# A change to a kernel

A Trainium2 kernel in raw Bass. Each change is traced through the code before it is run; then its result is given, and at the end why.

## The inputs

From the reference program:

~~~python
D_MODEL = 1024
BATCH = 1
SEQ = 256
DEPTH = 1
DEC_BATCH = 8
DEC_SEQ = 1
PAST_LEN = 256
PAGE_SIZE = 128
HEAD_DIM = 64
N_HEADS = D_MODEL // HEAD_DIM
ATTN_WIDTH = N_HEADS * HEAD_DIM
ROT_DIM = HEAD_DIM // 4
ROPE_THETA = 500000.0
MOBA_BLOCK = 256
MOBA_TOPK = 3
Q_CHUNK = 64
SSM_HEAD_DIM = 64
SSM_WIDTH = D_MODEL
SSM_HEADS = SSM_WIDTH // SSM_HEAD_DIM
SSM_GROUPS = 2
D_STATE = 128
CONV_W = 4
SSD_CHUNK = 128
CONV_DIM = SSM_WIDTH + 2 * SSM_GROUPS * D_STATE
MIX_WIDTH = ATTN_WIDTH + SSM_WIDTH
IN_COLS = 3 * ATTN_WIDTH + SSM_WIDTH + CONV_DIM + SSM_HEADS
PEER_HEADS = 8
PEER_NKEYS = 128
PEER_EXPERTS = PEER_NKEYS * PEER_NKEYS
PEER_QDIM = 256
PEER_TOPK = 16
PEER_CHUNK = 256
EPS = 1e-6
NEG_INF = -1e30
kernel_name = 'hybrid_moba_ssd_peer_step'
~~~

The reference program's inputs, by name, type and shape:

~~~text
x_prompt: float32 [1, 256, 1024]
x_sample: float32 [8, 1, 1024]
cache_k: float32 [1, 20, 128, 16, 64]
cache_v: float32 [1, 20, 128, 16, 64]
page_table: int32 [8, 2]
state_conv: float32 [1, 8, 3, 1536]
state_ssm: float32 [1, 8, 16, 64, 128]
g_mix: float32 [1, 1024]
w_in: float32 [1, 1024, 5648]
conv_w: float32 [1, 4, 1536]
conv_b: float32 [1, 1536]
dt_bias: float32 [1, 16]
a_log: float32 [1, 16]
d_skip: float32 [1, 16]
g_attn: float32 [1, 1024]
g_ssd: float32 [1, 1024]
w_out: float32 [1, 2048, 1024]
g_ffn: float32 [1, 1024]
peer_wq: float32 [1, 1024, 2048]
peer_keys: float32 [1, 8, 2, 128, 128]
peer_u: float32 [1, 16384, 1024]
peer_v: float32 [1, 16384, 1024]
g_final: float32 [1024]
~~~

## The kernel

This version passes the check below. Parts that the changes do not touch are left out, as marked.

~~~python
import math
from contextlib import ExitStack
import numpy as np
import concourse.bass as bass
from concourse import mybir
ALU = mybir.AluOpType
ACT = mybir.ActivationFunctionType
F32 = mybir.dt.float32
F32R = mybir.dt.float32r
BF16 = mybir.dt.bfloat16
U32 = mybir.dt.uint32
I32 = mybir.dt.int32
AX_X = mybir.AxisListType.X
P = 128
D = 1024
KD = D // P
TP = 256
NB = 8
NT = TP + NB
TT = TP // P
TILES = TT + 1
HD = 64
NH = 16
# ... lines 24 to 29 left out
CONV_CH = 12
# ... lines 31 to 33 left out
PROJ = 4 * KD + CONV_CH
MIXC = 2 * KD
PH = 8
NKEY = 128
TOPK = 16
RING = 4
HS, NS = 4, 6
# ... lines 41 to 44 left out
N_IN, N_OUT, N_Q = PROJ, KD * MIXC // KD, 2 * PH
# ... lines 46 to 50 left out
PIECE = 4 * P
RAW = 8
HL = 4
# ... lines 54 to 69 left out
(P_GMIX, P_CW, P_CB, P_DSK, P_GAT, P_GSSD, P_GFFN, P_GFIN, P_DTB, P_ALOG) = np.cumsum(
    [0, KD, CONV_CH * CONV_W, CONV_CH, KD, KD, KD, KD, KD, 1]).tolist()
P_ALL = P_ALOG + 1
# ... lines 73 to 99 left out
def build(nc, t):
    ctx = ExitStack()
    with ctx:
        def sb(name, shape, dt=F32, where=ctx):
            return where.enter_context(nc.sbuf_tensor(name, shape, dt))
        def ps(name, where, shape=(P, 512)):
            return where.enter_context(nc.psum_tensor(name, list(shape), F32))
# ... lines 107 to 122 left out
        par = sb("par", [P, P_ALL])
# ... lines 124 to 134 left out
            def link(*ins):
                for x in ins:
                    x.then_inc(s, 1)
                n[0] += len(ins)
                eng.wait_ge(s, n[0])
# ... lines 140 to 142 left out
            def link(*ins):
                for x in ins:
                    x.then_inc(s, 1)
                n[0] += len(ins)
                eng.wait_ge(s, base + n[0])
# ... lines 148 to 156 left out
        mix = sb("mix", [P, MIXC, NT], where=st)
# ... lines 158 to 179 left out
        with ExitStack() as early:
# ... lines 181 to 183 left out
            rstd = sb("rstd", [P, 2, NT], where=early)
        wo = sb("wo", [P, HL, 2, PIECE], F32R, where=st)
# ... lines 186 to 216 left out
        dtw = part(att[0:NH], 0, 6, NT)
# ... lines 218 to 235 left out
        tmp6, fe6 = part(flath, 3 * NB * P, KD, NB), part(flath, 3 * NB * P + KD * NB, KD, 2, NB)
        def mix_half(x, k):
            if x == 0:
                return mixr[:, k]
            return mixs[:, k - KD // 2] if KD // 2 <= k < KD else mixr[:, MIXC + k if k < KD else MIXC + k - KD // 2]
        pj = [ps(f"pj{i}", st) for i in range(2)]
        hd = [ps(f"hd{i}", st) for i in range(2)]
        swb, bcp, xbp, yb = ps("swb", st), ps("bcp", st), ps("xbp", st), ps("yb", st)
        o6_bank = [(bcp, xbp), (swb, yb)]
        out_bank = [pj[0], pj[1], bcp, xbp, swb, yb, hd[1], hd[0]]
# ... lines 246 to 256 left out
        squared, summed, var1, root1, normed, pj_copied = map(sem, ("squared", "summed", "var1", "root1", "normed", "pj_copied"))
        dt_ready, dt_a, dt_b, dt_c, dt_d, dec_in, dd_exp, te_in, te_out, acs_ready, tok_ready, tok_copied = map(sem, (
# ... lines 259 to 263 left out
        hs_full = [sem(f"hs_full{s}") for s in range(HS)]
        hs_out = [sem(f"hs_out{s}") for s in range(HS)]
# ... lines 266 to 274 left out
        (unit_used, picked, zeroed, q_spread, qk6_ready, own_ready, own_copied, max6, exp6, sel6_in, pt6_ready, pts_ready, cleared6, diffs6, rates6, fe_ready, spread6,
         v6_ready, v6_masked, att_s) = map(sem, (
             "unit_used", "picked", "zeroed", "q_spread", "qk6_ready", "own_ready", "own_copied", "max6", "exp6", "sel6_in",
             "pt6_ready", "pts_ready", "cleared6", "diffs6", "rates6", "fe_ready", "spread6", "v6_ready", "v6_masked", "att_s"))
        sq_c, pre_p, pre_l, pre1, xg_done, early_out = map(sem, ("sq_c", "pre_p", "pre_l", "pre1", "xg_done", "early_out"))
        sums_read, o_hi, o_lo, o_used, mix_hi, mix_lo = map(sem, (
            "sums_read", "out_hi", "out_lo", "out_used", "mix_hi", "mix_lo"))
# ... lines 282 to 286 left out
        c_own = sem("c_own")
        HALF = NB // 4
        CT = [CONV_CH - 4 + n for n in range(4)] + list(range(KD))
        def mixer_sync(sp):
            for n in range(4):
                sp.dma_start(res[:, 2 * n:2 * n + 2], t["x"][:, 2 * n:2 * n + 2]).then_inc(x_in[n], 16)
            def tile(i):
                s = i % RING
                sp.wait_ge(ring_used[s], i // RING + 1)
                sp.dma_start(ring[:, s], t["w_ring"][i].rearrange("p (a b) -> p a b", a=KD)).then_inc(ring_full[s], 16)
            def out_tile(i):
                sp.wait_ge(o_lo, 2 * (i - N_IN - RING) + 2)
                sp.dma_start(ring[:, i % RING], t["w_ring"][i].rearrange("p (a b) -> p a b", a=KD)).then_inc(ring_full[i % RING], 16)
            def state(c):
                s = c % HS
                if c >= HS:
                    sp.wait_ge(hs_out[s], 16 * (c // HS))
                    sp.wait_ge(ys_done, c - HS + 1)
                sp.dma_start(hs[:, s], t["state_ssm"][:, c]).then_inc(hs_full[s], 16)
            def state_out(c):
                sp.wait_ge(st_done, c + 1)
                sp.dma_start(t["ssm_s"][:, c], hs[:, c % HS]).then_inc(hs_out[c % HS], 16)
# ... lines 309 to 320 left out
            def values(n):
                q, m, g = n // (2 * NPG), n // NPG % 2, n % NPG
                if n == 1:
                    sp.wait_ge(ys_done, KD - 1)
                    for s in (1, 2):
                        sp.wait_ge(hs_out[s], 16 * (KD // HS))
                elif n == 2:
                    sp.wait_ge(pj_copied, N_IN)
# ... lines 329 to 335 left out
            for i in range(CONV_CH):
# ... lines 337 to 340 left out
                if 4 <= i < 4 + HS:
                    state(i - 4)
            sp.wait_ge(acs_kept, 16)
            def decay_rows(c):
# ... lines 345 to 347 left out
                sp.dma_start(bcx[:].rearrange("p j n -> p (j n)"), t["acs_rows"].rearrange("(c j) n -> c (j n)", j=2)[c:c + 1].broadcast_to([P, 2 * TP])
                             ).then_inc(bcx_in, 16)
            decay_rows(0)
            for c in range(KD):
                for n in range(4):
                    tile(CONV_CH + 4 * c + n)
# ... lines 354 to 357 left out
                    if n == 3 and 2 <= c < KD - HS + 2:
                        state(c - 2 + HS)
                    if c == 1:
                        if n == 0:
                            sp.wait_ge(ptab_in, 16)
                            sp.wait_ge(bc_kept, 16)
                            sp.wait_ge(silu_done, CONV_CH)
# ... lines 365 to 378 left out
            tile(N_IN)
            values(2)
            tile(N_IN + 1)
            values(4)
            for i in range(N_IN + 2, N_IN + RING):
# ... lines 384 to 388 left out
            for i in range(N_IN + RING, N_IN + RING + 2):
                out_tile(i)
            for j in range(SIDE):
                sp.dma_start(sel6[j * SPAN:j * SPAN + NH], t["sel"]).then_inc(sel6_in, 16)
            sp.wait_ge(qk_ready, 2 * KD)
            store(sp, t["k_out"], proj[:, K0:K0 + KD])
            sp.wait_ge(pj_copied, N_IN)
# ... lines 396 to 398 left out
            sp.sem_inc(early_over, 1)
            for i in range(N_IN + RING + 2, N_IN + N_OUT + RING):
                out_tile(i)
            for s in range(HS):
                sp.wait_ge(hs_out[s], 16 * (KD // HS))
            sp.wait_ge(out_done, 16 * outs[0])
            mixer_outs.append(outs[0])
# ... lines 406 to 412 stand in the diff
            pool.wait_ge(xdt_done, 1)
            for c in range(KD):
                s, g = c % HS, c * GROUPS // KD
                pool.wait_ge(bc_in, 16)
                pool.wait_ge(st_done, c)
                for h in range(HALF, NB + HALF, HALF):
                    b = slice(h - HALF, h)
                    fed_in = nc.gpsimd.tensor_tensor(up[:, b], bcb[:, 0, g, b], xdt[:, c, b].unsqueeze(2).broadcast_to([P, HALF, P]),
# ... lines 421 to 424 left out
                for h in range(HALF, NB + HALF, HALF):
                    b = slice(h - HALF, h)
                    sums = nc.gpsimd.tensor_tensor(hs[:, s, b], hs[:, s, b], up[:, b], ALU.add)
# ... lines 428 to 439 left out
            for c in range(KD - 1):
# ... lines 441 to 444 left out
                nc.gpsimd.tensor_tensor(to, mix[:, c, 0:TP], mix[:, c, 0:TP], ALU.mult).then_inc(sq_c, 1)
                if c:
# ... lines 447 to 449 left out
                    nc.gpsimd.tensor_tensor(sq_att[:, 0, 0:TP], sq_att[:, 0, 0:TP], to, ALU.add).then_inc(pre_p, 1)
            values(3)
            for n in range(2 * N_OUT):
# ... lines 453 to 456 left out
                pool.wait_ge(o_hi, n + 1)
                nc.gpsimd.tensor_tensor(wo[:, n % HL, 1], raw_o[:, n % RAW], wo[:, n % HL, 0].bitcast(F32), ALU.subtract
                                        ).then_inc(o_lo, 1)
        def mixer_tensor(pe):
            opened(pe, *ring_used)
            def tile(i):
                s = i % RING
                pe.wait_ge(ring_full[s], 16 * (i // RING) + 16)
                if i >= 2:
                    pe.wait_ge(pj_copied, i - 1)
                for k in range(KD):
                    if i == 0:
                        pe.wait_ge(xg_done, k + 1)
                    if i == 2 and k % 4 == 0:
                        pe.wait_ge(normed, k // 4 + 1)
                    mm = nc.tensor.matmul(pj[i % 2][:, 0:NT], ring[:, s, k], (xg if i < 2 else xn)[:, k], start=(k == 0), stop=(k == KD - 1))
                mm.then_inc(ring_used[s], 1)
            pe.wait_ge(picked, 2)
            flat = pick[:].rearrange("p c h -> p (c h)")
            for n in range(18):
                nc.tensor.matmul(yb[:, 0:P], flat, flat, start=True, stop=True)
            tile(0)
# ... lines 479 to 484 stand in the diff
            mm.then_inc(dt_ready, 1)
            def scores(c):
                if c == 0:
                    pe.wait_ge(bc_copied, 1)
                else:
                    pe.wait_ge(o_copied, 2 * c)
                pe.wait_ge(pj_copied, CONV_CH + 4 * c + 3)
                pe.wait_ge(qk_ready, 2 * c + 2)
                for j in range(2):
                    nc.tensor.transpose(hd[j][:, 3 * P:4 * P], proj[:, V0 + c, j * P:(j + 1) * P], ident)
                for q0, q1, k1, at in ((0, P, P, 0), (P, TP, TP, P)):
                    for j in range(2):
                        r = slice(j * HD, (j + 1) * HD)
                        mm = nc.tensor.matmul(hd[j][:, at:at + k1], proj[r, Q0 + c, q0:q1], proj[r, K0 + c, 0:k1], start=True, stop=True)
                        if q0:
                            mm.then_inc(s_ready, 1)
            def turn_probs(c):
                for j in range(2):
                    pe.wait_ge(p_ready, 2 * c + j + 1)
                    for n in range(3):
                        mm = nc.tensor.transpose(hd[j][:, n * P:(n + 1) * P], sc[:, j, n * P:(n + 1) * P], ident)
                    mm.then_inc(p_turned, 1)
            def attend(c):
                for n, (k, at) in enumerate(((0, 0), (0, P), (1, P))):
                    for j in range(2):
# ... lines 510 to 512 left out
                        mm = nc.tensor.matmul(hd[j][r, at:at + P], vtok[:, k, r], pt[:, j, n * P:(n + 1) * P],
# ... lines 514 to 531 left out
            def mixed(c):
                if c == 0:
                    pe.wait_ge(cleared6, 2)
                else:
                    pe.wait_ge(y_done, c)
                pe.wait_ge(w_ready, c + 1)
                pe.wait_ge(h0_copied, c + 1)
                for n, k in enumerate((0, 1, 1)):
                    for j in range(2):
                        r, at = slice(j * HD, (j + 1) * HD), j * TP + k * P
# ... lines 542 to 548 stand in the diff
                    for k in range(TT):
                        for j, src in enumerate((acs, dth, dtw[:, 4])):
                            at = (k * 3 + j) * NH
                            mm = nc.tensor.transpose(yb[:, at:at + NH], src[:, k * P:(k + 1) * P], cst[0:NH, C_ID:C_ID + NH])
                    mm.then_inc(tok_ready, 1)
                    pe.wait_ge(sel_in, 16)
                    pe.wait_ge(dd_exp, 1)
                    for c in range(KD):
# ... lines 557 to 559 left out
                if i == 7:
# ... lines 561 to 569 left out
                    pe.wait_ge(dt_a, 1)
                    for n, at in enumerate((B0, B0 + 1, C0, C0 + 1)):
                        mm = nc.tensor.transpose(hd[0][0:NB, n * P:(n + 1) * P], proj[:, at, TP:NT], ident)
                    mm.then_inc(bc_ready, 1)
            def key_unit(u):
# ... lines 575 to 579 left out
                for x in range(2):
                    c = 2 * cc + x
                    for j in range(SIDE):
                        mm = nc.tensor.matmul(part((swb, bcp)[q][j * SPAN:j * SPAN + NH], 0, NPG, P),
                                              q6w[:, x, q * SIDE + j, NH - 2 - 2 * c:2 * NH - 2 - 2 * c],
                                              key_slots[:, s, j, :, x], start=(c == 0), stop=(c == KD - 1))
                mm.then_inc(unit_used, 1)
            for c in range(KD):
                tile(CONV_CH + 4 * c)
                expand(c)
                tile(CONV_CH + 4 * c + 1)
                if c:
                    turn_probs(c - 1)
                tile(CONV_CH + 4 * c + 2)
# ... lines 594 to 599 left out
                tile(CONV_CH + 4 * c + 3)
# ... lines 601 to 605 left out
            def turn_sample_probs():
                pe.wait_ge(exp6, NQ)
                pe.wait_ge(pj_copied, N_IN - 1)
# ... lines 609 to 612 left out
            def value_unit(n):
# ... lines 614 to 617 left out
                for j in range(SIDE):
                    mm = nc.tensor.matmul(o6_bank[q][m][j * SPAN:j * SPAN + NH], pt6[:, q, g, j * SPAN:j * SPAN + NH],
# ... lines 620 to 623 left out
            pe.wait_ge(pj_copied, N_IN)
            for c in range(KD):
                for j in range(SIDE):
                    mm = nc.tensor.matmul(pj[1][j * SPAN:j * SPAN + NH, OWN:OWN + NQ], pick[:, c], qk6[:, c, j::SIDE],
                                          start=(c == 0), stop=(c == KD - 1))
            mm.then_inc(own_ready, 1)
            def group_sums(n):
                pe.wait_ge(sq_s, n + 1)
                for k in range(4):
                    of = sq1[:, k] if n else sq0[:, k] if k < 3 else mix[:, KD - 1]
# ... lines 634 to 645 left out
            def out_first(d):
                for a in range(2):
                    pe.wait_ge(mix_hi, a + 1)
                    pe.wait_ge(o_hi, a + 1)
                    for m in range(2):
                        if m == 1:
                            pe.wait_ge(o_lo, a + 1)
                        for k in range(4):
                            nc.tensor.matmul(out_bank[d][:, 0:NT], wo[:, a, m, k * P:(k + 1) * P], mix_half(0, KD + 4 * a + k),
                                             start=(a + m + k == 0), stop=False)
                for a in range(2):
                    pe.wait_ge(mix_lo, a + 1)
                    for k in range(4):
                        mm = nc.tensor.matmul(out_bank[d][:, 0:NT], wo[:, a, 0, k * P:(k + 1) * P], mix_half(1, KD + 4 * a + k),
                                              start=False, stop=False)
                    mm.then_inc(o_used, 1)
            def out_half(i, d, half, start, stop, rows=(0, 1)):
                for a in rows:
                    n = 2 * (i - N_IN) + a
                    if half:
                        pe.wait_ge(mix_lo, a + 1)
                    pe.wait_ge(o_hi, n + 1)
                    for kind, (m, x) in enumerate(((0, 0), (0, 1), (1, 0))):
                        if m == 1:
                            pe.wait_ge(o_lo, n + 1)
                        for k in range(4):
                            mm = nc.tensor.matmul(out_bank[d][:, 0:NT], wo[:, n % HL, m, k * P:(k + 1) * P],
# ... lines 673 to 678 stand in the diff
                    at = c * NB + q * SIDE
                    mm = nc.tensor.matmul(hd[1][:, at:at + SIDE], v6[:, q, c * P:(c + 1) * P], row_of, start=True, stop=True)
                mm.then_inc(v6_ready, 1)
            def spread_rates():
                pe.wait_ge(fe_ready, 2 * NQ)
                pe.wait_ge(sel6_in, 16 * SIDE)
                for c in range(KD):
                    at = KD * NB + c * 2 * NB
                    mm = nc.tensor.matmul(hd[1][:, at:at + 2 * NB], sel6[:, c], fe[:].rearrange("p a b -> p (a b)"), start=True, stop=True)
                mm.then_inc(spread6, 1)
            def late_sums():
                pe.wait_ge(var_p, 1)
                pe.wait_ge(pre_l, 1)
                nc.tensor.matmul(hd[0][:, 0:NB], ones, rr[:, 3, 0:NB], start=True, stop=True).then_inc(sum_l, 1)
            pe.sem_inc(early_over, 1)
            pe.wait_ge(pj_copied, N_IN)
# ... lines 695 to 697 left out
            out_half(N_IN + 1, 1, 1, True, False)
# ... lines 699 to 702 left out
            out_half(N_IN + 2, 2, 1, True, False)
# ... lines 704 to 706 left out
            nc.tensor.matmul(hd[0][:, 0:TP], ones, sq_att[:, 0, 0:TP], start=True, stop=False)
            nc.tensor.matmul(hd[0][:, 0:TP], ones, sq_att[:, KD - 1, 0:TP], start=False, stop=True).then_inc(sum_p, 1)
            value_unit(6)
            out_half(N_IN + 3, 3, 1, True, False, (0,))
            value_unit(7)
            values(0)
            out_half(N_IN + 3, 3, 1, False, False, (1,))
            values(1)
            out_half(N_IN + 4, 4, 1, True, False)
            spread_rates()
            out_half(N_IN + 5, 5, 1, True, False)
# ... lines 718 to 725 stand in the diff
            out_half(N_IN + 14, 7, 1, True, False)
            out_half(N_IN + 15, 7, 0, False, True)
        def mixer_scalar(act):
            act.dma_start(par[:], t["par"]).then_inc(par_in, 16)
            for n in range(4):
                act.wait_ge(x_in[n], 16)
                if n == 2:
# ... lines 733 to 738 left out
            nc.scalar.activation(rstd[:, 0], rstd[:, 0], ACT.Sqrt).then_inc(root1, 1)
            def copy(i):
                at = CT[i] if i < CONV_CH else (Q0, K0, V0, Z0)[(i - CONV_CH) % 4] + (i - CONV_CH) // 4
                act.wait_ge(ring_used[i % RING], i // RING + 2)
                nc.scalar.copy(proj[:, at, :], pj[i % 2][:, 0:NT]).then_inc(pj_copied, 1)
            def silu(i):
                act.wait_ge(conv_done, i + 1)
                nc.scalar.activation(proj[:, CT[i], 0:TP], cv[:, i % 2], ACT.Silu, bias=par[:, P_CB + CT[i]:P_CB + CT[i] + 1]
                                     ).then_inc(silu_done, 1)
            def silu_samples(n):
                act.wait_ge(convs_done, n + 1)
                a, b = ((KD, CONV_CH), (0, KD))[n]
# ... lines 751 to 766 left out
            def probs_out(c):
                for j in range(2):
                    act.wait_ge(p_turned, 2 * c + j + 1)
                    nc.scalar.copy(pt[:, j], hd[j][:, 0:3 * P]).then_inc(pt_copied, 1)
            def attended(c):
                for j in range(2):
                    r = slice(j * HD, (j + 1) * HD)
                    act.wait_ge(o_ready, 2 * c + j + 1)
                    nc.scalar.copy(mix[r, c, 0:TP], hd[j][r, 0:TP]).then_inc(o_copied, 1)
            def copied_early(i):
# ... lines 777 to 786 stand in the diff
            act.wait_ge(dec_in, 2)
            nc.scalar.activation(dd[:, 0], dd[:, 0], ACT.Exp).then_inc(dd_exp, 1)
            act.wait_ge(te_in, TT)
            nc.scalar.activation(dtw[:, 1, 0:TP], dtw[:, 0, 0:TP], ACT.Exp).then_inc(te_out, 1)
            copy(3)
            silu(0)
            silu(1)
            copy(4)
# ... lines 795 to 799 left out
            for i in range(6, CONV_CH):
                if i == 8:
# ... lines 802 to 804 left out
                    nc.scalar.copy(brow.rearrange("b a n -> b (a n)"), hd[0][0:NB]).then_inc(bc_copied, 1)
                    act.wait_ge(bc_copied, 1)
                    act.dma_start(t["bc_rows"].rearrange("a b n -> b a n"), brow).then_inc(bc_kept, 16)
                if i == 10:
                    act.wait_ge(bc_kept, 16)
                    act.wait_ge(dd_done, 1)
                    act.dma_start(wide, t["bc_rows"].rearrange("(o a) b n -> o (a b n)", o=1).broadcast_to([P, 2 * GROUPS * NB * P])
# ... lines 812 to 814 left out
            silu(CONV_CH - 1)
            silu_samples(1)
            def decay_state(c):
                s = c % HS
                act.wait_ge(hs_full[s], 16 * (c // HS) + 16)
# ... lines 820 to 829 left out
            def spread(c):
# ... lines 831 to 835 left out
                for j in range(2):
                    r = slice(j * HD, (j + 1) * HD)
                    nc.scalar.copy(q6w[r, c % 2, :, NH - 2 + j], proj[r, Q0 + c, TP:NT]).then_inc(q_spread, 1)
            def gates(n):
                act.wait_ge(pj_copied, CONV_CH + 16 * n + 16)
                k = slice(Z0 + 4 * n, Z0 + 4 * n + 4)
                nc.scalar.activation(proj[:, k], proj[:, k], ACT.Silu).then_inc(z_done, 1)
            def squares(n):
                act.wait_ge(gated, n + 1)
                if n == 0:
                    act.wait_ge(st_done, KD)
                    nc.scalar.activation(sq0, mix[:, KD:KD + 3], ACT.Square)
                    nc.scalar.activation(mix[:, KD - 1], mix[:, KD + 3], ACT.Square).then_inc(sq_s, 1)
                else:
                    nc.scalar.activation(sq1, mix[:, KD + 4:MIXC], ACT.Square).then_inc(sq_s, 1)
            for c in range(KD):
                if c:
                    exps(c - 1)
                copy(CONV_CH + 4 * c)
# ... lines 855 to 857 left out
                copy(CONV_CH + 4 * c + 1)
# ... lines 859 to 861 left out
                copy(CONV_CH + 4 * c + 2)
# ... lines 863 to 869 left out
                copy(CONV_CH + 4 * c + 3)
                if c < KD - 1:
                    decay_state(c + 1)
            def sample_exps(b):
                act.wait_ge(hs_out[0], 16 * (KD // HS))
# ... lines 875 to 877 left out
            def out_high(first, end):
                for n in range(first, end):
                    s = n // 2 % RING
                    act.wait_ge(ring_full[s], 16 * ((N_IN + n // 2) // RING) + 16)
                    if n >= HL:
                        act.wait_ge(o_used, n - HL + 1)
                    nc.scalar.copy(wo[:, n % HL, 0], raw_o[:, n % RAW]).then_inc(o_hi, 1)
# ... lines 885 to 892 left out
            act.wait_ge(hs_out[0], 16 * (KD // HS))
# ... lines 894 to 900 left out
            for n in range(2):
                act.wait_ge(mixed_s, 4 * n + 4)
                nc.scalar.copy(mixr[:, KD + 4 * n:KD + 4 * n + 4], mix[:, KD + 4 * n:KD + 4 * n + 4]).then_inc(mix_hi, 1)
# ... lines 904 to 912 left out
            nc.scalar.activation(sq_att[:, KD - 1, 0:TP], mix[:, KD - 1, 0:TP], ACT.Square).then_inc(sq_p, 1)
# ... lines 914 to 917 left out
            for n in range(2):
                act.wait_ge(mixed_p, 4 * n + 4)
                nc.scalar.copy(mixr[:, 4 * n:4 * n + 4, 0:TP], mix[:, 4 * n:4 * n + 4, 0:TP]).then_inc(mix_hi, 1)
            out_high(10, 12)
            act.wait_ge(att_s, 1)
            nc.scalar.activation(sq_att[:, :, TP:NT], mix[:, 0:KD, TP:NT], ACT.Square).then_inc(sq_l, 1)
# ... lines 924 to 928 left out
            nc.scalar.copy(mixr[:, 0:KD, TP:NT], mix[:, 0:KD, TP:NT]).then_inc(mix_hi, 1)
            out_high(16, 2 * N_OUT)
        def mixer_vector(dve):
# ... lines 932 to 937 left out
            def link(*ins):
                for x in ins:
                    n = mark(x)
                dve.wait_ge(own, n)
            link(nc.vector.memset(pick[:], 0.0))
            for j in range(2):
                nc.vector.memset(pick[j * HD:(j + 1) * HD].rearrange("p c h -> p (c h)")[:, j::NH + 2], 1.0).then_inc(picked, 1)
            dve.wait_ge(par_in, 16)
            for n in range(4):
                dve.wait_ge(x_in[n], 16)
                for k in (2 * n, 2 * n + 1):
                    nc.vector.tensor_scalar(xg[:, k], res[:, k], par[:, P_GMIX + k:P_GMIX + k + 1], None, ALU.mult).then_inc(xg_done, 1)
                if n:
                    dve.wait_ge(squared, n + 1)
                    link(nc.vector.tensor_tensor(sq[:, 0:2], sq[:, 0:2], sq[:, 2 * n:2 * n + 2], ALU.add))
            nc.vector.tensor_tensor(sq[:, 0], sq[:, 0], sq[:, 1], ALU.add).then_inc(pre1, 1)
            dve.wait_ge(summed, 1)
            link(nc.vector.tensor_scalar(rstd[:, 1], hd[0][:, 0:NT], 1.0 / D, EPS, ALU.mult, ALU.add))
            nc.vector.reciprocal(rstd[:, 0], rstd[:, 1]).then_inc(var1, 1)
            dve.wait_ge(root1, 1)
            def evict_early(i):
                dve.wait_ge(ring_used[i], 2)
                nc.vector.tensor_tensor(proj[:, CT[i]], pj[i][:, 0:NT], rstd[:, 0], ALU.mult).then_inc(early_out, 1)
            evict_early(0)
            def conv(i):
                c = CT[i]
                to = cv[:, i % 2]
                cw = [par[:, P_CW + c * CONV_W + j:P_CW + c * CONV_W + j + 1] for j in range(CONV_W)]
# ... lines 966 to 969 left out
                for j in (1, 2):
                    link(nc.vector.scalar_tensor_tensor(out=to[:, j:TP], in0=proj[:, c, 0:TP - j], scalar=cw[3 - j],
                                                        in1=to[:, j:TP], op0=ALU.mult, op1=ALU.add))
                nc.vector.tensor_copy(tail_p[:, c], proj[:, c, TP - 3:TP])
                nc.vector.scalar_tensor_tensor(out=to[:, 3:TP], in0=proj[:, c, 0:TP - 3], scalar=cw[0],
                                               in1=to[:, 3:TP], op0=ALU.mult, op1=ALU.add).then_inc(conv_done, 1)
            def conv_samples(n):
                a, b = ((KD, CONV_CH), (0, KD))[n]
                dve.wait_ge(old_in, 16)
                link(nc.vector.tensor_copy(conv_s[:, a:b, :, 0:CONV_W - 1], old_s[:, a:b]),
                     nc.vector.tensor_copy(conv_s[:, a:b, :, 3], proj[:, a:b, TP:NT]))
                nc.vector.tensor_copy(tail_s[:, a:b], conv_s[:, a:b, :, 1:CONV_W])
                cwb = par[:, P_CW + a * CONV_W:P_CW + b * CONV_W].rearrange("p (c w) -> p c w", w=CONV_W).unsqueeze(2).broadcast_to(
                    [P, b - a, NB, CONV_W])
                link(nc.vector.tensor_tensor(cs4[:, a:b], conv_s[:, a:b], cwb, ALU.mult))
# ... lines 985 to 1001 stand in the diff
            link(nc.vector.tensor_scalar(w, u, 1.0, None, ALU.subtract))
            link(nc.vector.tensor_tensor(w, e, w, ALU.subtract), nc.vector.reciprocal(q, u))
            link(nc.vector.tensor_tensor(w, w, q, ALU.mult))
            conv(1)
            dve.wait_ge(dt_d, 1)
            link(nc.vector.tensor_tensor(w, w, ab, ALU.add))
            link(nc.vector.scalar_tensor_tensor(out=dth[:], in0=x, scalar=0.0, in1=w, op0=ALU.max, op1=ALU.add))
            link(nc.vector.tensor_scalar(u, dth[:], par[0:NH, P_ALOG:P_ALOG + 1], -1.0, ALU.mult, ALU.mult),
# ... lines 1010 to 1012 left out
            for k in range(TT):
                link(nc.vector.tensor_tensor_scan(acs[:, k * P:(k + 1) * P], u[:, k * P:(k + 1) * P],
                                                  q[:, k * P:(k + 1) * P], 0.0, ALU.add, ALU.add))
# ... lines 1016 to 1021 left out
            nc.vector.tensor_tensor(w[:, 0:TP], ab[:, 0:TP], dth[:, 0:TP], ALU.mult).then_inc(acs_ready, 1)
# ... lines 1023 to 1028 left out
            nc.vector.tensor_copy(tokh[:].rearrange("p k j h -> p (k j h)"), yb[:, 0:TT * 3 * NH]).then_inc(tok_copied, 1)
# ... lines 1030 to 1038 left out
            for k in range(TT):
                at = k * GROUPS * P
                nc.vector.tensor_tensor(cb[:, k], bcp[:, at:at + GROUPS * P].rearrange("p (g t) -> p g t", g=GROUPS),
                                        cmask.unsqueeze(1).broadcast_to([P, GROUPS, P]), ALU.mult).then_inc(cb_copied, 1)
# ... lines 1043 to 1046 left out
            for i in range(8, CONV_CH):
                conv(i)
            conv_samples(1)
            def ssd_in(c):
# ... lines 1051 to 1053 left out
                for k in range(TT):
                    te = tokh[:, k, 2, 2 * c:2 * c + 2].unsqueeze(2).broadcast_to([P, 2, HD])
# ... lines 1056 to 1075 left out
            def ssd_state(c):
                dve.wait_ge(h0_copied, c + 1)
                for j in range(2):
                    f = slice(j * HD, (j + 1) * HD)
                    ins = nc.vector.scalar_tensor_tensor(out=h1[:, c, f], in0=h0[:, f], scalar=eb[:, j, P - 1:P],
                                                         in1=xbp[:, TP + P + j * HD:TP + P + (j + 1) * HD],
                                                         op0=ALU.mult, op1=ALU.add)
                ins.then_inc(h1_done, 1)
            def ssd_out(c):
                dve.wait_ge(y_ready, c + 1)
                for j in range(2):
                    r = slice(j * HD, (j + 1) * HD)
                    ins = nc.vector.scalar_tensor_tensor(out=mix[r, c + KD, 0:TP], in0=proj[r, c + X0, 0:TP],
                                                         scalar=par[r, P_DSK + c:P_DSK + c + 1], in1=yb[r, j * TP:(j + 1) * TP],
                                                         op0=ALU.mult, op1=ALU.add)
                ins.then_inc(y_done, 1)
            def sample_out(c):
# ... lines 1093 to 1095 left out
                link(nc.vector.tensor_tensor(u5[:], hs[:, c % HS], bcb[:, 1, g], ALU.mult))
                link(nc.vector.tensor_reduce(mix[:, c + KD, TP:NT], u5[:], AX_X, ALU.add))
                nc.vector.scalar_tensor_tensor(out=mix[:, c + KD, TP:NT], in0=proj[:, c + X0, TP:NT],
                                               scalar=par[:, P_DSK + c:P_DSK + c + 1], in1=mix[:, c + KD, TP:NT],
                                               op0=ALU.mult, op1=ALU.add).then_inc(ys_done, 1)
            def rope(c, n):
                at = (Q0, K0)[n] + c
                dve.wait_ge(pj_copied, CONV_CH + 4 * c + n + 1)
# ... lines 1104 to 1110 left out
                nc.vector.tensor_tensor(proj[:, at, :], tmp[:, 0], tmp[:, 1], ALU.add).then_inc(qk_ready, 1)
            def gate(n):
# ... lines 1113 to 1116 left out
                nc.vector.tensor_tensor(mix[:, k], mix[:, k], proj[:, Z0 + 4 * n:Z0 + 4 * n + 4], ALU.mult).then_inc(gated, 1)
            def masked(c):
                at = []
                for j in range(2):
                    dve.wait_ge(s_ready, 2 * c + j + 1)
                    at.append(mark(nc.vector.tensor_tensor(sc[:, j], hd[j][:, 0:3 * P], amask, ALU.add)))
# ... lines 1123 to 1127 left out
                for j in range(2):
                    nc.vector.tensor_copy(vtok[:, j], hd[j][:, 3 * P:4 * P])
# ... lines 1130 to 1168 left out
            def sample_factors():
                dve.wait_ge(rates6, 1)
                link(nc.vector.tensor_tensor(s6[:, 7], s6[:, 2], s6[:, 4], ALU.mult))
                link(nc.vector.tensor_tensor(s6[:, 7], s6[:, 7], s6[:, 5], ALU.add))
# ... lines 1173 to 1178 left out
            def ssd_scaled(n):
                dve.wait_ge(root_s, n + 1)
                for k in range(4 * n, 4 * n + 4):
                    nc.vector.scalar_tensor_tensor(out=mix[:, KD + k], in0=mix[:, KD + k], scalar=par[:, P_GSSD + k:P_GSSD + k + 1],
                                                   in1=tmp[:, n], op0=ALU.mult, op1=ALU.mult).then_inc(mixed_s, 1)
            dve.wait_ge(qk_ready, 2 * KD)
            for n in range(GROUPS):
                dve.wait_ge(sum_s, n + 1)
                nc.vector.tensor_scalar(tmp[:, n], sum_bank[n][:, 0:NT], GROUPS / D, EPS, ALU.mult, ALU.add).then_inc(sums_read, 1)
# ... lines 1188 to 1192 left out
            def mix_low(at, n, to, cols):
                dve.wait_ge(mix_hi, at)
                k = slice(4 * n, 4 * n + 4)
                return nc.vector.tensor_tensor(to[:, :, cols], mix[:, k, cols], mixr[:, k, cols].bitcast(F32), ALU.subtract)
            lows = [mixr[:, MIXC:MIXC + 4], mixs, mixr[:, MIXC + 4:MIXC + 8], mixr[:, MIXC + 8:MIXC + 12]]
            for n in (2, 3):
                mix_low(n - 1, n, lows[n], slice(0, NT)).then_inc(mix_lo, 1)
            def values_kept(q):
                dve.wait_ge(unit_used, KU + 2 * NPG * (q + 1))
                dve.wait_ge(hs_out[1 + q], 16 * (KD // HS))
                for m, bank in enumerate(o6_bank[q]):
                    nc.vector.tensor_tensor(part(v6[:, q], m * 4 * P, NH // 2, HD), part(bank, 0, NH // 2, HD),
                                            head_of[:, m * NH // 2:(m + 1) * NH // 2].unsqueeze(2).broadcast_to([P, NH // 2, HD]),
# ... lines 1206 to 1213 left out
            link(nc.vector.tensor_scalar(rr[:, 0, 0:TP], hd[0][:, 0:TP], 1.0 / D, EPS, ALU.mult, ALU.add))
# ... lines 1215 to 1217 left out
            for k in range(KD):
                nc.vector.scalar_tensor_tensor(out=mix[:, k, 0:TP], in0=mix[:, k, 0:TP], scalar=par[:, P_GAT + k:P_GAT + k + 1],
                                               in1=rr[:, 0, 0:TP], op0=ALU.mult, op1=ALU.mult).then_inc(mixed_p, 1)
            for n in (0, 1):
                mix_low(n + 3, n, lows[n], slice(0, TP)).then_inc(mix_lo, 1)
            dve.wait_ge(spread6, 1)
            dve.wait_ge(hs_out[3], 16 * (KD // HS))
            link(nc.vector.tensor_copy(fe6, part(hd[1], KD * NB, KD, 2, NB)))
            dve.wait_ge(v6_ready, NQ)
            link(nc.vector.tensor_tensor(o6[:], proj[:, V0:V0 + KD, TP:NT], fe6[:, :, 1], ALU.mult),
                 nc.vector.tensor_tensor(tmp6, part(hd[1], 0, KD, NB), fe6[:, :, 0], ALU.mult))
# ... lines 1229 to 1241 stand in the diff
            dve.wait_ge(mixed_l, 1)
            for n in (0, 1):
                mix_low(5, n, lows[n], slice(TP, NT)).then_inc(mix_lo, 1)
        st.close()
        for x in passing:
            nc.release_semaphore(passing[x])
        N_U = NPIECE // 2
        MT = TT * P
        LATE = NKEY - R0
        with ExitStack() as s8:
            split = sb("split", [P, 2, KD, NT], F32R, where=s8)
            acts = sb("acts", [P, NKEY, TP], where=s8)
            hl = sb("hl", [P, HL, 2, PIECE], F32R, where=s8)
# ... lines 1255 to 1294 left out
            ab = view(2, TT, PH + 1, TOPK).bitcast(U32)
# ... lines 1296 to 1331 left out
            base, freed = (N_IN + N_OUT) // RING, N_IN // RING
            order = [("q", 0), ("q", 1), ("s", 0), ("q", 2), ("s", 1), ("q", 3), ("s", 2), ("s", 3)]
            with nc.Block() as block:
                @block.sync
                def _(sp):
                    mixer_sync(sp)
                    sp.dma_start(keyt, t["keys"]).then_inc(keys_in, 16)
                    for i in range(RING, N_Q):
# ... lines 1340 to 1344 left out
                        sp.dma_start(ring[:, s], t["w_ring"][N_IN + N_OUT + i].rearrange("p (a b) -> p a b", a=KD)).then_inc(ring_full[s], 16)
# ... lines 1346 to 1352 left out
                    def stream(first, end):
                        with sp.Fori(first, end) as i:
# ... lines 1355 to 1380 left out
                    for b in range(NB):
# ... lines 1382 to 1387 left out
                        sp.dma_start(xb[:, b % 2], t["x_rows"][b:b + 1].broadcast_to([P, D])).then_inc(x_in8[b % 2], 16)
# ... lines 1389 to 1628 left out
                def _(act):
# ... lines 1630 to 1633 left out
                    def high(piece):
                        r = piece % RAW
                        act.wait_ge(raw_full[r], 16 * (piece // RAW) + 16)
                        if piece >= HL:
                            act.wait_ge(used, piece - HL + 1)
                        nc.scalar.copy(hl[:, r % HL, 0], raw[:, r]).then_inc(hi_done, 1)
                    for k in range(KD):
                        nc.scalar.activation(sq8[:, k], res[:, k], ACT.Square).then_inc(sq8_done, 1)
                    def q_high(n):
                        t = RING + n // 2
                        act.wait_ge(ring_full[t % RING], 16 * (base + t // RING) + 16)
                        if n >= HL:
                            act.wait_ge(q_used, n - HL + 1)
                        nc.scalar.copy(hl[:, n % HL, 0], raw[:, n % RAW]).then_inc(q_hi, 1)
# ... lines 1648 to 1756 left out
                def _(dve):
                    mixer_vector(dve)
                    for d in range(KD):
                        i = 7 + d if d < 7 else 2 * d + 1
                        dve.wait_ge(o_used, 2 * i + 2)
                        nc.vector.tensor_tensor(res[:, d, :], res[:, d, :], out_bank[d][:, 0:NT], ALU.add).then_inc(res_done, 1)
# ... lines 1763 to 1771 left out
                    for n in range(BR):
                        w = BW // BR
                        nc.vector.tensor_scalar(bkey[:, n, 0:w], iota[:, 0:w], float(n * w), None, ALU.add).then_inc(cleared, 1)
# ... lines 1775 to 1778 left out
                    nc.vector.tensor_tensor(sq8[:, 0], sq8[:, 0], sq8[:, 1], ALU.add).then_inc(pre8, 1)
# ... lines 1780 to 1857 left out
                    nc.vector.scalar_tensor_tensor(out=eidx[:], in0=ig[:, 0, TP:NT], scalar=float(P), in1=ig[:, 1, TP:NT],
                                                   op0=ALU.mult, op1=ALU.add).then_inc(eidx_done, 1)
# ... lines 1860 to 1897 left out
                    def low(g, n):
                        r = LO_V[n]
                        dve.wait_ge(hi_done, g * RAW + (N_U + r + 1))
                        nc.vector.tensor_tensor(hl[:, r % HL, 1], raw[:, r], hl[:, r % HL, 0].bitcast(F32), ALU.subtract).then_inc(lo_dve, 1)
                    def dot(b):
# ... lines 1903 to 1905 left out
                        nc.vector.tensor_reduce(hdot[:, 0, b:b + 1], prod, AX_X, ALU.add).then_inc(dot_done, 1)
# ... lines 1907 to 1953 left out
def kernel(**inputs):
# ... lines 1955 to 1968 left out
    par = np.zeros((P, P_ALL), np.float32)
# ... lines 1970 to 2020 left out
~~~

## The check

Each version is built for the chip and then run in the instruction-level simulator with its race detector on. The run must end, and the outputs must be finite and agree with the reference within bounds. A version can fail by a data race, a semaphore race, a deadlock, NaN or inf, wrong values, a read of memory that it has not written, or a refusal by the build. The simulator fills memory that was never written with NaN and refuses most reads of bytes that still belong to an earlier tile.

## Change 1, to the kernel above

~~~diff
--- before.py
+++ after.py
@@ -406,7 +406,7 @@
             sp.wait_ge(mixed_l, 1)
             sp.wait_ge(reopened, 1)
         def mixer_gpsimd(pool):
-            pool.wait_ge(normed, 2)
+            pool.wait_ge(dt_a, 1)
             pool.wait_ge(early_out, 2)
             nc.gpsimd.memset(q6w.rearrange("p a b n -> p (a b n)"), 0.0).then_inc(zeroed, 1)
             pool.wait_ge(dds_done, 1)
@@ -479,6 +479,7 @@
             pe.wait_ge(cst_in, 16)
             pe.wait_ge(pre1, 1)
             nc.tensor.matmul(hd[0][:, 0:NT], ones, sq[:, 0], start=True, stop=True).then_inc(summed, 1)
+            tile(1)
             pe.wait_ge(wdt_in, 16)
             for k in range(KD):
                 mm = nc.tensor.matmul(hd[1][0:NH, 0:NT], wdt[:, k], xg[:, k], start=(k == 0), stop=(k == KD - 1))
@@ -542,7 +543,7 @@
                         mm = nc.tensor.matmul(yb[r, at:at + P], h0[:, r] if n == 2 else xtok[:, k, r],
                                               cs[:, j] if n == 2 else wgt[:, j, k * P:(k + 1) * P], start=(n < 2), stop=(n != 1))
                 mm.then_inc(y_ready, 1)
-            for i in range(1, CONV_CH):
+            for i in range(2, CONV_CH):
                 tile(i)
                 if i == 6:
                     pe.wait_ge(acs_ready, 1)
@@ -673,6 +674,22 @@
                                                   mix_half(x, half * KD + 4 * a + k),
                                                   start=(start and a + kind + k == 0), stop=(stop and a + kind + k == 6))
                     mm.then_inc(o_used, 1)
+            def out_closed(i, d):
+                first = 2 * (i - N_IN)
+                for a in range(2):
+                    pe.wait_ge(o_hi, first + a + 1)
+                    for m in range(2):
+                        if m == 1:
+                            pe.wait_ge(o_lo, first + a + 1)
+                        for k in range(4):
+                            nc.tensor.matmul(out_bank[d][:, 0:NT], wo[:, (first + a) % HL, m, k * P:(k + 1) * P], mix_half(0, 4 * a + k),
+                                             start=False, stop=False)
+                for a in range(2):
+                    pe.wait_ge(mix_lo, 5 + a)
+                    for k in range(4):
+                        mm = nc.tensor.matmul(out_bank[d][:, 0:NT], wo[:, (first + a) % HL, 0, k * P:(k + 1) * P], mix_half(1, 4 * a + k),
+                                              start=False, stop=(a + k == 4))
+                    mm.then_inc(o_used, 1)
             def values(q):
                 pe.wait_ge(v6_masked, 2 * q + 2)
                 for c in range(KD):
@@ -718,8 +735,9 @@
             late_sums()
             pe.wait_ge(att_s, 1)
             out_half(N_IN + 6, 6, 1, True, False)
-            pe.wait_ge(mix_lo, 6)
-            for d in range(6):
+            pe.wait_ge(mix_hi, 5)
+            out_closed(N_IN + 7, 0)
+            for d in range(1, 6):
                 out_half(N_IN + 7 + d, d, 0, False, True)
             out_half(N_IN + 13, 6, 0, False, True)
             pe.wait_ge(var_l, 1)
@@ -777,10 +795,10 @@
                 act.wait_ge(early_out, i + 1)
                 act.sem_inc(pj_copied, 1)
             copied_early(0)
+            copied_early(1)
             act.wait_ge(dt_a, 1)
             nc.scalar.activation(dtw[:, 2], dtw[:, 1], ACT.Exp, scale=-1.0).then_inc(dt_b, 1)
             nc.scalar.activation(par[0:NH, P_ALOG:P_ALOG + 1], par[0:NH, P_ALOG:P_ALOG + 1], ACT.Exp).then_inc(dt_b, 1)
-            copied_early(1)
             act.wait_ge(dt_c, 1)
             nc.scalar.activation(dtw[:, 1], dtw[:, 3], ACT.Ln).then_inc(dt_d, 1)
             copy(2)
@@ -985,17 +1003,17 @@
                 link(nc.vector.tensor_reduce(cvs[:, a:b], cs4[:, a:b], AX_X, ALU.add))
                 nc.vector.tensor_tensor(cvs[:, a:b], cvs[:, a:b], par[:, P_CB + a:P_CB + b].unsqueeze(2).broadcast_to([P, b - a, NB]),
                                         ALU.add).then_inc(convs_done, 1)
-            x, ab, e, u, w, q = (dtw[:, j] for j in range(6))
-            dve.wait_ge(dt_ready, 1)
-            link(nc.vector.tensor_tensor(x, hd[1][0:NH, 0:NT], rstd[0:NH, 0], ALU.mult))
-            link(nc.vector.tensor_scalar(x, x, par[0:NH, P_DTB:P_DTB + 1], None, ALU.add))
-            nc.vector.scalar_tensor_tensor(out=ab, in0=x, scalar=-1.0, in1=x, op0=ALU.mult, op1=ALU.max).then_inc(dt_a, 1)
             for half in range(2):
                 k = slice(half * KD // 2, (half + 1) * KD // 2)
                 nc.vector.tensor_tensor(xn[:, k], xg[:, k], rstd[:, 0].unsqueeze(1).broadcast_to([P, KD // 2, NT]), ALU.mult
                                         ).then_inc(normed, 1)
             conv(0)
             evict_early(1)
+            x, ab, e, u, w, q = (dtw[:, j] for j in range(6))
+            dve.wait_ge(dt_ready, 1)
+            link(nc.vector.tensor_tensor(x, hd[1][0:NH, 0:NT], rstd[0:NH, 0], ALU.mult))
+            link(nc.vector.tensor_scalar(x, x, par[0:NH, P_DTB:P_DTB + 1], None, ALU.add))
+            nc.vector.scalar_tensor_tensor(out=ab, in0=x, scalar=-1.0, in1=x, op0=ALU.mult, op1=ALU.max).then_inc(dt_a, 1)
             dve.wait_ge(dt_b, 2)
             nc.vector.tensor_scalar(u, e, 1.0, None, ALU.add).then_inc(dt_c, 1)
             dve.wait_ge(dt_c, 1)
@@ -1229,13 +1247,12 @@
             nc.vector.tensor_tensor(mix[:, 0:KD, TP:NT], tmp6, o6[:], ALU.add).then_inc(att_s, 1)
             dve.wait_ge(sq_l, 1)
             nc.vector.tensor_reduce(rr[:, 3, 0:NB], sq_att[:, :, TP:NT].rearrange("p k b -> p b k"), AX_X, ALU.add).then_inc(pre_l, 1)
+            dve.wait_ge(att_s, 1)
+            link(nc.vector.tensor_tensor(tmp6, mix[:, 0:KD, TP:NT], par[:, P_GAT:P_GAT + KD].unsqueeze(2).broadcast_to([P, KD, NB]),
+                                         ALU.mult))
             dve.wait_ge(sum_l, 1)
             link(nc.vector.tensor_scalar(rr[:, 0, TP:NT], hd[0][:, 0:NB], 1.0 / D, EPS, ALU.mult, ALU.add))
             nc.vector.reciprocal(rr[:, 0, TP:NT], rr[:, 0, TP:NT]).then_inc(var_l, 1)
-            dve.wait_ge(att_s, 1)
-            dve.wait_ge(hs_out[3], 16 * (KD // HS))
-            link(nc.vector.tensor_tensor(tmp6, mix[:, 0:KD, TP:NT], par[:, P_GAT:P_GAT + KD].unsqueeze(2).broadcast_to([P, KD, NB]),
-                                         ALU.mult))
             dve.wait_ge(root_l, 1)
             nc.vector.tensor_tensor(mix[:, 0:KD, TP:NT], tmp6, rr[:, 0, TP:NT].unsqueeze(1).broadcast_to([P, KD, NB]), ALU.mult
                                     ).then_inc(mixed_l, 1)
~~~

### Trace

1. The hunks, in order.
- Pool: the wait before the `q6w` memset goes from `normed` 2 to `dt_a` 1.
- PE: `tile(1)` moves ahead of the dt matmuls (`pj[1]`, `ring[1]`, `ring_used[1]`, `hd[1]`), and the loop starts at 2.
- PE: new `out_closed(i, d)` (`wo`, `mixr`, `mixs`, `out_bank[d]`, `o_hi`, `o_lo`, `mix_lo`, `o_used`).
- PE: `mix_lo` 6 becomes `mix_hi` 5, and d=0 goes through `out_closed`.
- ACT: `copied_early(1)` moves before the `dt_a` wait.
- DVE: `normed`, `conv(0)` and `evict_early(1)` move before the dt block.
- DVE: the `tmp6` product moves before `sum_l`, and one `hs_out[3]` wait goes.

2. Can the early chain stall?
- PE: `tile(0)`, `summed`, `tile(1)`, dt matmuls. `tile(1)` needs `ring_full[1]` 16. Sync sends it once `ring_used[1]` is 1, a condition met without `tile(1)`. It has no `pj_copied` wait, as i<2, and takes `ring_used[1]` to 2.
- DVE: `summed`, `var1`, `root1`, `evict_early(0)`, `normed` twice, `conv(0)`, `evict_early(1)` on `ring_used[1]` 2, then `dt_ready`. PE supplies both without needing `normed` or `dt_a`; `tile(2)`, which needs `normed`, comes later.
- ACT: `early_out` 1, `early_out` 2, `dt_a`, two `dt_b` increments. DVE raises `early_out` twice before it waits on `dt_ready`, and asks for `dt_b` 2 only after raising `dt_a`. No cycle.

3. Is `pj_copied` still right? ACT adds 1 for tile 0, 1 for tile 1, then `copy(2)`. The order of increments is unchanged. PE `tile(2)` needs 1 and writes `pj[0]`; `tile(3)` needs 2 and overwrites `pj[1]`, whose eviction is complete at `early_out` 2. `tile(1)` itself writes `pj[1]` for the first time, as the warm-up matmuls use `yb`. `hd[1]` is read only after `dt_ready`. The bank of `summed` is `hd[0]`, separate. This holds.

4. Could the early `xn` write hit what PE still reads? PE reads `xg` in `tile(1)` and in the dt matmuls while DVE writes `xn` from `xg`. Previously the dt block came first, so `dt_ready` stood between the dt matmuls and `xn`. `tile(1)`, however, followed dt and read `xg` with no order against the `xn` writes; that version passes, so `xn` and `xg` must be disjoint. For `wdt`, the allocation lines are left out, as are those of `cv` and `tail_p`, which `conv(0)` now also writes before `dt_ready`. The printed lines show no overlap with `wdt`; a small residual doubt stays.

5. Does `conv(0)` depend on the dt block? It reads `proj[:, CT[0]]` from `evict_early(0)`, and the conv weights in `par`. ACT later rewrites only the `P_ALOG` column of `par`, disjoint from `P_CW`. Four lines of `conv` are left out. If they wait for `pj_copied` 1 or `early_out` 1, both arrive without dt. Its writes go to `cv[:, 0]` and `tail_p`, and in the old order `conv(0)` already ran beside live `dtw` values, so `cv[:, 0]` does not overlap `dtw`. The names `x, ab, e, u, w, q` are bound before their first use in either order.

6. What did the Pool wait protect? `q6w` may lie over early buffers. Old `normed` 2 implied the dt matmuls, `dt_a` and the two `xn` operations. New `dt_a` 1 comes after `normed`, `conv(0)`, `evict_early(1)` and `dt_ready` on DVE. The Trainium skill calls the VectorE queue strict FIFO and warns that a same-engine read after write still wants a semaphore. Here the hazard is a Pool write after DVE reads, and `dt_a` sits on an operation behind two `link` waits. `squares(0)` likewise increments only on its second operation to cover both. `dt_ready` covers PE's `tile(1)` and `wdt` reads, since the skill has MATMULs completing in program order. Everything earlier is covered.

7. The same for PE at i == 7, `pe.wait_ge(dt_a, 1)` before `hd[0]` is rewritten: the `hd[0]` read by DVE is linked ahead of `var1`, so it is still ordered.

8. `out_closed(N_IN + 7, 0)`: first = 14.
- a=0 uses slot 14 % 4 = 2, `o_hi` 15, `o_lo` 15. a=1 uses slot 3, with 16 and 16.
- The high products take `mix_half(0, 0..7)` = `mixr[:, 0..7]`. `mix_hi` counts 2 (SSD halves), 2 (prompt), 1 (samples) = 5, so all columns are written.
- The low products: a=0 gives `mixr[:, MIXC..MIXC+3]` = `lows[0]`, a=1 gives `mixs` = `lows[1]`. `mix_lo` counts 2, then 4, then 5 and 6 for sample columns of n=0 and n=1. Waits 5 and 6 match.
- Terms per a and k: high-high, low weight with high mix, high weight with low mix. That equals `out_half`'s three kinds. `stop` at a+k == 4 is only a=1, k=3, the last matmul. `start` is False, joining bank 0's open group, the same as the replaced call.

9. Slot reuse and progress: tiles 0 to 6 give `o_used` 14. `o_hi` 15 and 16 need `o_used` 11 and 12, met. Are they raised before `mix_hi` 5? ACT lines between are left out, but `out_high(16, ...)` directly follows `mix_hi` 5, so 12 to 15 were issued ahead. Piece 18 overwrites slot 2 at `o_used` 15, the increment after all three uses by a=0. Piece 19 needs 16, after a=1. DVE's `res` add for d=0 waits `o_used` 2*7+2 = 16, after the closing matmul. Good.

10. Does waiting inside `out_closed` deadlock? `mix_lo` 5 needs DVE past `mixed_l` and `mix_hi` 5; `mixed_l` needs `root_l`, `var_l`, `sum_l`, whose PE part is in `late_sums`, already issued. While PE does the high products DVE writes the TP:NT columns of `mixr[:, MIXC..]` and `mixs`, disjoint from `mixr[:, 0:8]`. The tiles d=1..5 read low halves only after `mix_lo` 6. Closed.

11. The `tmp6` move: its old reader is the operation that raises `att_s`, and `att_s` 1 is still waited on. The product reads `mix` samples, which are final at `att_s` and rewritten only later by DVE. The removed `hs_out[3]` wait repeats one made before `fe6` with the same target 32, and increments never fall. `link` finishes `tmp6` before the product into `mix`. `rr[:, 0, TP:NT]` keeps its link before the reciprocal, and `var_l` its place before `hd[0]` is reused by PE.

12. The changes keep their counts, and the moved waits are implied by others. The riskiest access is the `xn` and `conv(0)` writes ahead of `dt_ready`, beside PE's reads of `xg` and `wdt`; for `xg`, the old unordered `tile(1)` closes it, and for `wdt` the layout is unseen. In the tail, `pe.wait_ge(mix_lo, 5 + a)` closes the new early reads. The forecast is a pass, with a data race through an unseen overlap as the alternative.

Verdict before the run: it passes the check (chance of passing: 83 in 100).

### Result

The version passed the check.

## Why change 1 passed

A near version failed with a data race:

~~~text
RaceCondition: Single-core race (core 0)
WRITE(rstd) without proper synchronization with prior op READ(rstd) which is DVE instruction #27, but this WRITE is only synchronized with DVE instructions through #26.
Prior Instruction I-11455 : DVE TensorTensor wait:S[dt_ready]>=1 out=[dt.float32@att_set:[[2320, 16], [1, 264]]] in=[dt.float32@hd1_set:[[512, 16], [1, 264]], dt.float32@rstd_set:[[528, 16], [1, 264]]] op=AluOpType.mult  update:S[c_own]++1
Current Instruction I-2307 :  PL Memset wait:S[early_out]>=2 out=[dt.float32@rstd_set:[[528, 128], [1, 480]]] mode=Const constant=0  update:S[zeroed]++1
~~~

From that version to this one:

~~~diff
--- before.py
+++ after.py
@@ -407,5 +407,5 @@
             sp.wait_ge(reopened, 1)
         def mixer_gpsimd(pool):
-            pool.wait_ge(normed, 2)
+            pool.wait_ge(dt_a, 1)
             pool.wait_ge(early_out, 2)
             nc.gpsimd.memset(q6w.rearrange("p a b n -> p (a b n)"), 0.0).then_inc(zeroed, 1)
~~~

The risky access is the Pool memset of `q6w`. The message places it in `rstd_set`, the storage of the `rstd[:, 0]` operand that DVE reads. The 528 in both patterns is the step from one partition to the next, 2 * 264 elements, and the memset writes 480 elements in each of 128 partitions against the read's 264 in 16. The change moves the dt block behind the `normed` products and `evict_early(1)`, so the last early read of `rstd` is `link(nc.vector.tensor_tensor(x, hd[1][0:NH, 0:NT], rstd[0:NH, 0], ALU.mult))`. In the passing kernel that read stood ahead of the products that raise `normed`, so `pool.wait_ge(normed, 2)` covered it.

The near version kept that wait after the move. With `early_out` 2 it reached DVE only through #26, likely `evict_early(1)`. The read waiting on `dt_ready` is #27, so the memset raced with I-11455.

In this version `pool.wait_ge(dt_a, 1)` closes it. `dt_a` is raised by the third dt operation, after two `link` waits, the first of which waits for the read to complete. The earlier `xn` and eviction reads are ahead of it on DVE, whose queue the Trainium skill's TensorE page calls strict FIFO.

The rule comes from the message: a write into shared bytes must be synchronized with the last read. The code supplies the semaphore that does it.

On a chip. No chip run of this version is shown, and a pass in the simulator leaves that open.

The trace in hindsight. Step 6 decided it: it asked what the Pool wait protected and followed `dt_a` behind two `link` waits on DVE. It did not name `rstd`; "`q6w` may lie over early buffers" was a guess at left-out allocation, and the near version's message confirms it.

Steps 4 and 5 rested on unseen lines for `wdt`, `cv` and `conv`; the pass settles those doubts for the simulator only. Step 9 inferred that pieces 12 to 15 come before `mix_hi` 5 from lines left out, and the completed run supports it. Its counts recompute: pieces 14 and 15, slots 2 and 3, `mix_hi` 5, `mix_lo` 5 and 6, `o_used` 16.

To carry over. When a block is moved later on one engine, recheck every semaphore that stood for its completion to another engine, above all where that engine then writes storage laid over a buffer the block reads.
